# A change to a kernel

A Trainium2 kernel in raw Bass. Each change is traced through the code before it is run; then its result is given, and at the end why.

## The inputs

From the reference program:

~~~python
D_MODEL = 1024
BATCH = 1
SEQ = 512
DEPTH = 2
DEC_BATCH = 8
DEC_SEQ = 16
PAST_LEN = 128
CHUNK = 64
GROUP_W = D_MODEL // 4
HEAD_DIM = 64
N_HEADS_G = GROUP_W // HEAD_DIM
POOL_WINDOWS = (2, 4, 8, 16)
POOL_GW = GROUP_W // len(POOL_WINDOWS)
POOL_STATE = max(POOL_WINDOWS) - 1
CONV_W = 3
RWKV_DECAY_RANK = 32
RWKV_A_RANK = 32
RWKV_GATE_RANK = 64
RWKV_IN = 3 * GROUP_W + RWKV_DECAY_RANK + RWKV_A_RANK + RWKV_GATE_RANK
RWKV_SPLITS = (GROUP_W, 2 * GROUP_W, 3 * GROUP_W, 3 * GROUP_W + RWKV_DECAY_RANK,
               3 * GROUP_W + RWKV_DECAY_RANK + RWKV_A_RANK)
POOL_IN = GROUP_W
CONV_IN = 3 * GROUP_W
SB_IN = 3 * GROUP_W
PROJ_IN = POOL_IN + RWKV_IN + CONV_IN + SB_IN
PROJ_SPLITS = (POOL_IN, POOL_IN + RWKV_IN, POOL_IN + RWKV_IN + CONV_IN)
D_FF = 256 * ((8 * D_MODEL // 3 + 255) // 256)
Q_BLOCK = 128
RMS_EPS = 1e-6
GN_EPS = 64e-5
kernel_name = 'hybrid_stream_encoder_step'
_drawn_inputs = setup_inputs
def setup_inputs(seed: int = 0) -> dict:
    key = jax.random.key(seed)
    kk = jax.random.split(key, 32)
    L, D, G, H, N = DEPTH, D_MODEL, GROUP_W, N_HEADS_G, HEAD_DIM
    def nrm(i, shape, s):
        return jax.random.normal(kk[i], shape, jnp.float32) * s
    return {
        'x_prompt': nrm(0, (BATCH, SEQ, D), 1.0),
        'x_sample': nrm(1, (DEC_BATCH, DEC_SEQ, D), 1.0),
        'cache_sb_k': nrm(2, (L, DEC_BATCH, PAST_LEN, H, N), 1.0),
        'cache_sb_v': nrm(3, (L, DEC_BATCH, PAST_LEN, H, N), 1.0),
        'state_wkv': nrm(4, (L, DEC_BATCH, H, N, N), 0.5),
        'state_shift': nrm(5, (L, DEC_BATCH, RWKV_IN), 1.0),
        'state_conv': nrm(6, (L, DEC_BATCH, CONV_W - 1, G), 1.0),
        'state_pool': nrm(7, (L, DEC_BATCH, POOL_STATE, G), 1.0),
        'norm_g': 1.0 + nrm(8, (L, 6, D), 0.05),
        'ffn_w_gate': nrm(9, (L, 2, D, D_FF), D ** -0.5),
        'ffn_w_up': nrm(10, (L, 2, D, D_FF), D ** -0.5),
        'ffn_w_down': nrm(11, (L, 2, D_FF, D), D_FF ** -0.5),
        'w_in': nrm(12, (L, D, PROJ_IN), D ** -0.5),
        'w_out': nrm(13, (L, D, D), D ** -0.5),
        'pool_w': nrm(14, (L, len(POOL_WINDOWS), POOL_GW, POOL_GW), POOL_GW ** -0.5),
        'pool_scale': 1.0 + nrm(15, (L, G), 0.1),
        'rwkv_mu': jax.random.uniform(kk[16], (L, RWKV_IN), jnp.float32),
        'rwkv_w0': jax.random.uniform(kk[17], (L, G), jnp.float32, -6.0, -1.0),
        'rwkv_w2': nrm(18, (L, RWKV_DECAY_RANK, G), 0.1),
        'rwkv_a0': nrm(19, (L, G), 0.1),
        'rwkv_a2': nrm(20, (L, RWKV_A_RANK, G), 0.1),
        'rwkv_g2': nrm(21, (L, RWKV_GATE_RANK, G), RWKV_GATE_RANK ** -0.5),
        'rwkv_k_k': 1.0 + nrm(22, (L, G), 0.1),
        'rwkv_k_a': 1.0 + nrm(23, (L, G), 0.1),
        'rwkv_r_k': nrm(24, (L, H, N), 0.1),
        'rwkv_ln_w': 1.0 + nrm(25, (L, G), 0.05),
        'rwkv_ln_b': nrm(26, (L, G), 0.02),
        'conv_w': nrm(27, (L, CONV_W, G), CONV_W ** -0.5),
    }
def setup_inputs(seed=0):
    import zlib
    import numpy as np
    out = dict(_drawn_inputs(seed))
    spreads = {}
    factors = {'rwkv_ln_w': 3.159, 'rwkv_ln_b': 7.579}
    for name, (base, spread) in spreads.items():
        noise = np.random.default_rng([zlib.crc32(name.encode()), seed]).standard_normal(out[name].shape)
        drawn = base * np.exp(spread * noise) if base else spread * noise
        out[name] = __import__('jax').numpy.asarray(drawn.astype(out[name].dtype))
    for name, factor in factors.items():
        out[name] = (out[name] * factor).astype(out[name].dtype)
    return out
~~~

## The kernel

This version passes the check below. Parts that the changes do not touch are left out, as marked.

~~~python
import math
from contextlib import ExitStack
import concourse.bass as bass
from concourse import mybir
from concourse.alu_op_type import AluOpType as ALU
F32 = mybir.dt.float32
F32R = mybir.dt.float32r
ACT = mybir.ActivationFunctionType
P = 128
DEPTH, D, TP, NSTR, TS, PAST = 2, 1024, 512, 8, 16, 128
T = TP + NSTR * TS
TT = T // P
PT = TP // P
HALF = T // 2
DC = D // P
G = D // 4
GC = G // P
NH, HD = 4, 64
# ... lines 19 to 22 left out
RC = RWKV_IN // P
# ... lines 24 to 26 left out
CH = 64
NCH = P // CH
DECAY = math.exp(-0.5)
# ... lines 30 to 34 left out
W_TILES = W_RWKV + W_CONV + W_POOL + W_SB
NW = len(W_TILES)
# ... lines 37 to 46 left out
CON = {}
# ... lines 48 to 54 left out
def constants(np):
# ... lines 56 to 62 left out
    put("headones", (i // HD == j // HD) * 1.0)
    put("see_prompt", np.where(j < i, 0.0, -1e30))
    put("see_sample", np.where((j < i) & (i // TS == j // TS), 0.0, -1e30))
    tok = np.arange(T)
    put("reset", np.tile(np.where(tok < TP, tok % CH != 0, (tok - TP) % TS != 0) * 1.0, (P, 1)))
    win = np.array([[2, 8], [4, 16]])[np.arange(P) // 64]
    put("iw", 1.0 / win)
    put("icnt", 1.0 / np.minimum(win[:, :, None], np.arange(16)[None, None, :] + 1))
    for name, b in (("tri_prompt", CH), ("tri_sample", TS)):
        same = i // b == j // b
        put(name, np.stack([(i < j) & same, (i <= j) & same], 1) * 1.0)
    put("level1", ((i // 2 == j // 2) & (i > j)) * 1.0)
    put("levels", np.stack([(i // (2 * b) == j // (2 * b)) & (i // b < j // b) for b in (1, 2, 4, 8, 16, 32)], 1) * 1.0)
    put("rowmask", (i // TS == np.arange(NSTR)[None, :]) * 1.0)
# ... lines 77 to 82 stand in the diff
        sems = {}
        def sem(name):
            if name not in sems:
                sems[name] = es.enter_context(nc.semaphore(name))
            return sems[name]
        def sb(name, shape, dt=F32, stack=es):
            return stack.enter_context(nc.sbuf_tensor(name, shape, dt))
# ... lines 90 to 92 left out
        SCR = sb("scratch", [P, 2, T])
        ACC = sb("square_sums", [P, T])
        CONS = sb("consts", [P, KEPT])
# ... lines 96 to 101 left out
        scope = ExitStack()
        H = sb("h_split", [P, DC, 2, T], F32R, scope)
        scope.close()
        scope = ExitStack()
# ... lines 106 to 108 left out
        scope = ExitStack()
        HID = sb("hidden_split", [P, FT, 2, T], F32R, scope)
        scope.close()
        scope = ExitStack()
        IO = sb("token_rows", [P, TT, D], stack=scope)
        scope.close()
        scope = ExitStack()
# ... lines 116 to 118 left out
        XS = sb("xs", [P, RC, T], stack=mix)
        SBQ = sb("sb_qkv", [P, 6, T], stack=mix)
        CS = sb("decay_sum", [P, GC, T], stack=mix)
        CSP = sb("decay_sum_before", [P, GC, T], stack=mix)
        BA = sb("kk_a", [P, GC, T], stack=mix)
        KK = sb("kk", [P, GC, T], stack=mix)
        GA = sb("gate", [P, GC, T], stack=mix)
        BV = sb("bonus_v", [P, GC, T], stack=mix)
        scope = ExitStack()
# ... lines 128 to 138 left out
        scope = ExitStack()
        VT = sb("v_rows", [P, TT, G], stack=scope)
        VC = sb("v_cache", [P, NSTR, G], stack=scope)
        KC = sb("k_cache", [P, NSTR, G], stack=scope)
        KCT = sb("k_cacheT", [P, GC, NSTR, PAST], stack=scope)
        QM = sb("q_masked", [P, GC, NSTR * (P + TS)], stack=scope)
        KE = sb("keep", [P, 2, TP + 8], stack=scope)
        AT = sb("attnT", [P, 2, 4, P], stack=scope)
        scope.close()
        scope = ExitStack()
        LTG = sb("beta_scores", [P, NH, 2, P], stack=scope)
        KTG = sb("kappa_scores", [P, NH, 2, P], stack=scope)
        X = sb("inv", [P, NH, P], stack=scope)
        XTR = sb("invT", [P, NH, P], stack=scope)
# ... lines 153 to 160 stand in the diff
        RH = sb("rhs", [P, G], stack=scope)
        NU = sb("minus_u", [P, G], stack=scope)
        ST = sb("state_prompt", [P, GC, P], stack=scope)
        STS = sb("state_sample", [P, NSTR, GC, P], stack=scope)
        TRI = sb("triangles", [P, 2, P], stack=scope)
        LEV1 = sb("level1_mask", [P, P], stack=scope)
        LEV = sb("level_masks", [P, 6, P], stack=scope)
# ... lines 168 to 170 left out
        IDENT = CONS[:, CON["ident"][0]:CON["ident"][0] + P]
# ... lines 172 to 174 left out
        PS = es.enter_context(nc.psum_tensor("ps", [P, 8, 512], F32))
        PSF = PS[:].rearrange("p b n -> p (b n)")
# ... lines 177 to 194 left out
        EXPS = SCR[:].rearrange("p s t -> p (s t)")[:, 0:3 * G].rearrange("p (k g n) -> p k g n", k=3, g=GC)
# ... lines 196 to 200 left out
        def base(l, s, seg):
            return l * LAYER_BLOCKS[s] + (0, FFN_BLOCKS, FFN_BLOCKS + MIX_BLOCKS[s])[seg]
# ... lines 203 to 207 left out
        def _(sp):
# ... lines 209 to 228 left out
            with sp.Fori(0, DEPTH) as l:
# ... lines 230 to 245 left out
                for t, w in enumerate(W_TILES):
                    load_block(t % 2, (k0, k1)[t % 2] + t // 2, w_in_v[l, :, :, w * P:(w + 1) * P])
                    if t == 1:
                        sp.wait_ge(sem("y_added"), 1 + (l * 3 + 1) * DC)
                        sp.dma_start(STIN[0:NSTR, :], io["state_shift"][l]).then_inc(sem("state_loaded"), 16)
                        sp.dma_start(STIN2[0:2 * NSTR, 0:G], io["state_conv"][l].rearrange("b t n -> (b t) n")).then_inc(sem("state_loaded"), 16)
                        sp.dma_start(STIN2[0:POOL_ST * NSTR, G:2 * G], io["state_pool"][l].rearrange("b t n -> (b t) n")).then_inc(sem("state_loaded"), 16)
# ... lines 253 to 266 left out
                sp.dma_start(io["p_conv"][l, 0], OUTS[0:2, 896:896 + G]).then_inc(sem("tails_stored"), 16)
                sp.dma_start(io["s_conv"][l].rearrange("b t n -> (b t) n"), OUTS[2:2 + 2 * NSTR, 896:896 + G]).then_inc(sem("tails_stored"), 16)
                sp.dma_start(io["s_pool"][l].rearrange("b t n -> (b t) n"), OUTS[0:NSTR * POOL_ST, 1152:1152 + G]).then_inc(sem("tails_stored"), 16)
                sp.dma_start(io["p_pool"][l, 0], OUTS[0:POOL_ST, 1408:1408 + G]).then_inc(sem("tails_stored"), 16)
# ... lines 271 to 273 left out
                sp.wait_ge(sem("kv_out"), (l + 1) * TT)
                for src, a, b in ((KT, "p_sb_k", "s_sb_k"), (VT, "p_sb_v", "s_sb_v")):
                    sp.dma_start(io[a][l, 0].rearrange("(i p) h n -> p i (h n)", p=P), src[:, 0:PT, :]).then_inc(sem("kv_stored"), 16)
                    sp.dma_start(io[b][l].rearrange("b t h n -> (b t) (h n)"), src[:, PT, :]).then_inc(sem("kv_stored"), 16)
# ... lines 278 to 286 left out
                sp.wait_ge(sem("scores_masked"), l * TT + PT)
                at, n = CON["tri_sample"]
                sp.dma_start(TRI[:].rearrange("p a n -> p (a n)"), io["consts"][:, at:at + n]).then_inc(sem("sample_tri_loaded"), 16)
                sp.wait_ge(sem("prompt_state_out"), l + 1)
                for g in range(2):
                    for e in range(2):
                        sp.dma_start(io["p_wkv"][l, 0, 2 * g + e], ST[64 * e:64 * e + 64, g, 64 * e:64 * e + 64]).then_inc(sem("wkv_stored"), 16)
# ... lines 294 to 310 left out
            sp.wait_ge(sem("y_stored"), TT * 16)
# ... lines 312 to 314 left out
        def _(pool):
            def low(s, k):
                pool.wait_ge(sem(f"hi_ready{s}"), k + 2)
                nc.gpsimd.tensor_tensor(WSP[s][:, 1], RAW[s][:], WSP[s][:, 0].bitcast(F32), ALU.subtract).then_inc(sem(f"lo_ready{s}"), 1)
            for s in (0, 1):
                pool.sem_inc(sem(f"lo_ready{s}"), 1)
            with pool.Fori(0, DEPTH) as l:
                with pool.Fori(0, FFN_BLOCKS) as b:
                    low(0, base(l, 0, 0) + b)
                    low(1, base(l, 1, 0) + b)
                with pool.Fori(0, NW // 2) as b:
# ... lines 326 to 332 stand in the diff
                    low(0, base(l, 0, 2) + b)
                    low(1, base(l, 1, 2) + b)
        @block.scalar
        def _(act):
            A = nc.scalar.activation
            def round_weights(s, k):
                act.wait_ge(sem(f"raw_loaded{s}"), 16 * (k + 1))
                act.wait_ge(sem(f"block_used{s}"), k)
                A(WSP[s][:, 0], RAW[s][:], ACT.Copy).then_inc(sem(f"hi_ready{s}"), 1)
# ... lines 342 to 344 left out
            def prenorm(p):
                for c in range(DC):
                    act.wait_ge(sem("x_ready"), p * DC + c + 1)
# ... lines 348 to 351 left out
                A(COLS[:], PS[:, 7, 0:TT], ACT.Sqrt, bias=EPSC[:, 0:1], scale=1.0 / D).then_inc(sem("pre_root"), 1)
                for c in range(DC):
                    act.wait_ge(sem("h_full"), p * DC + c + 1)
                    A(H[:, c, 0, :], SCR[:, c % 2, :], ACT.Copy).then_inc(sem("h_hi"), 1)
# ... lines 356 to 366 left out
            def postnorm(p, half):
                act.wait_ge(sem("post_summed"), p + 1)
                four = 4.0 if half else 1.0
                A(COLS[:], PS[:, 7, 0:TT], ACT.Sqrt, bias=EPSC[:, 1:2] if half else EPSC[:, 0:1], scale=four / D).then_inc(sem("post_root"), 1)
            def ffn(l, f):
                n = l * 2 + f
                with act.Fori(0, FT // 2) as i:
                    for jj in (0, 1):
# ... lines 375 to 382 left out
                        A(HID[:, j, 0, :], HB, ACT.Copy).then_inc(sem("hidden_hi"), 1)
# ... lines 384 to 387 left out
            act.drain()
            nc.scalar.copy(EPSC[:, 2:3], EPSC[:, 0:1]).then_inc(sem("y_squares"), 1)
            act.drain()
# ... lines 391 to 395 left out
            with act.Fori(0, DEPTH) as l:
# ... lines 397 to 399 left out
                for t, w in enumerate(W_TILES):
# ... lines 401 to 403 left out
                    if w in W_RWKV or w in W_POOL:
# ... lines 405 to 408 left out
                        A(ds[:, c, :, pre:], src[:, 1, TP - HALF:HALF].rearrange("p (b t) -> p b t", b=NSTR), ACT.Copy).then_inc(sem("u_out"), 1)
                    else:
                        dst = SBQ[:, w - W_SB[0], :] if w in W_SB else CV[:, w - W_CONV[0], :]
                        A(halves(dst), src, ACT.Copy).then_inc(sem("u_out"), 1)
                    round_weights(t % 2, k + 1)
                    if t == DECAY_AT - 1:
# ... lines 415 to 417 left out
                        act.drain().then_inc(sem("gates_ready"), 1)
                    if t == DECAY_AT:
# ... lines 420 to 422 left out
                        act.drain().then_inc(sem("decay_ready"), 1)
                    if t == A_AT:
# ... lines 425 to 427 left out
                        act.drain().then_inc(sem("a_ready"), 1)
                    if t == GATE_AT:
# ... lines 430 to 432 left out
                        act.drain().then_inc(sem("gate_ready"), 1)
# ... lines 434 to 437 left out
                A(H[:, 4:6, 0, :], CV[:, 4:6, :], ACT.Copy).then_inc(sem("conv_hi"), 1)
# ... lines 439 to 441 left out
                act.drain().then_inc(sem("pool_hi"), 1)
                act.wait_ge(sem("attn_region"), l + 1)
                for i in range(TT):
                    act.wait_ge(sem("kv_turned"), l * TT + i + 1)
                    A(KT[:, i, :], PS[:, i % 2, 0:G], ACT.Copy)
                    A(VT[:, i, :], PS[:, i % 2, G:2 * G], ACT.Copy)
                    act.drain().then_inc(sem("kv_out"), 1)
                act.wait_ge(sem("kc_turned"), l + 1)
                A(KCT[:].rearrange("p g b n -> p (g b n)"), PSF[:, 1024:3072], ACT.Copy).then_inc(sem("kcT_out"), 1)
                def attnT_out(u):
# ... lines 452 to 454 left out
                    nb = (u // NH + 1) if u < PT * NH else 2
                    A(AT[:, u % 2, 0:nb, :], PS[:, 2 + u % 2, 0:nb * P].rearrange("p (b n) -> p b n", b=nb), ACT.Copy).then_inc(sem("attnT_out"), 1)
                for u in range(UNITS + 1):
                    if u < UNITS:
                        n = P * (u // NH + 1) if u < PT * NH else 2 * P
# ... lines 460 to 462 left out
                        A(KE[:, u % 2, 0:n], PS[:, u % 2, 0:n], ACT.Sigmoid, scale=-HD ** -0.5)
                        A(SIG[:, u % 2, 0:n], PS[:, u % 2, 0:n], ACT.Sigmoid, scale=HD ** -0.5)
                        act.drain().then_inc(sem("sig_ready"), 1)
                    if u >= 1:
                        attnT_out(u - 1)
                act.wait_ge(sem("attn_done"), (l + 1) * UNITS)
                A(H[:, 6:8, 0, 0:TP], PS[:, 4:6, :], ACT.Copy)
# ... lines 470 to 493 stand in the diff
                            A(NU[64 * c:64 * c + 64, :], PS[64 * c:64 * c + 64, 1, 0:G], ACT.Copy, scale=-1.0).then_inc(sem("u_done"), 1)
                    else:
                        act.wait_ge(sem("stateT_in"), l + 1)
                        A(STS[:].rearrange("p b g n -> p (b g n)"), PSF[:, 0:2048], ACT.Copy).then_inc(sem("stateT_out"), 1)
                        act.wait_ge(sem("state_rhs_in"), l + 1)
                        A(T1[:].rearrange("p h n -> p (h n)")[:, 0:G], PS[:, 4, 0:G], ACT.Copy).then_inc(sem("state_rhs_out"), 1)
                        act.wait_ge(sem("u_in"), l * (PT * NCH + 1) + PT * NCH + 1)
                        A(NU[:, :], PS[:, 1, 0:G], ACT.Copy, scale=-1.0).then_inc(sem("u_done"), 1)
                    act.wait_ge(sem("yr_in"), q + 1)
                    A(CSP[:, :, ts], PS[:, 2:4, 0:P], ACT.Copy).then_inc(sem("yr_out"), 1)
                    if tt == PT - 1:
                        act.wait_ge(sem("prompt_state_in"), l + 1)
                        A(ST[:], PS[:, 4, 0:G].rearrange("p (g n) -> p g n", g=2), ACT.Copy).then_inc(sem("prompt_state_out"), 1)
                    if sample:
                        act.wait_ge(sem("sample_state_in"), l + 1)
                        A(SBF[:, 0:2048], PSF[:, 0:2048], ACT.Copy).then_inc(sem("sample_state_out"), 1)
                act.wait_ge(sem("var_in"), l + 1)
                A(SCR[:].rearrange("p g (a n) -> p (g a) n", a=2), PS[:, 4:8, 0:HALF], ACT.Sqrt, bias=EPSC[:, 2:3], scale=1.0 / HD).then_inc(sem("var_root"), 1)
                act.wait_ge(sem("yr_ready"), l + 1)
                A(H[:, 2:4, 0, :], SCR[:], ACT.Copy).then_inc(sem("yr_hi"), 1)
# ... lines 514 to 517 left out
            for i in range(TT):
                act.wait_ge(sem("rows_in"), i + 1)
                A(IO[:, i, :], PSF[:, (i % 2) * 1024:(i % 2) * 1024 + 1024], ACT.Copy).then_inc(sem("out_rows"), 1)
        @block.vector
        def _(dve):
            V = nc.vector
            fence = dve.drain
            def prenorm(p):
# ... lines 526 to 528 left out
                def full(c):
                    V.scalar_tensor_tensor(out=SCR[:, c % 2, :], in0=XT[:, c, :], scalar=vec("norm_g", norm_index + c),
                                           in1=PSF[:, 2048:2048 + T], op0=ALU.mult, op1=ALU.mult).then_inc(sem("h_full"), 1)
# ... lines 532 to 539 left out
            def rstd_rows():
                V.reciprocal(COLS[:], COLS[:])
                fence()
                V.tensor_tensor(ACC[:].rearrange("p (i n) -> p i n", i=TT), IDENT.unsqueeze(1).broadcast_to([P, TT, P]),
                                COLS[:].unsqueeze(2).broadcast_to([P, TT, P]), ALU.mult).then_inc(sem("diagonals"), 1)
# ... lines 545 to 555 left out
            def postnorm(p, Y=Y):
# ... lines 557 to 559 left out
                for c in range(DC):
# ... lines 561 to 564 left out
                    fence().then_inc(sem("x_ready"), 1)
# ... lines 566 to 593 left out
            fence().then_inc(sem("x_ready"), DC)
            with dve.Fori(0, DEPTH) as l:
# ... lines 596 to 638 left out
                R_, K_, V_ = XS[:, 0:2, :], XS[:, 2:4, :], XS[:, 4:6, :]
# ... lines 640 to 702 left out
                for g in range(GC):
# ... lines 704 to 712 left out
                    for e in range(2):
                        pr = slice(64 * e, 64 * e + 64)
# ... lines 715 to 718 left out
                    for e in range(2):
                        pr = slice(64 * e, 64 * e + 64)
# ... lines 721 to 756 left out
                V.tensor_tensor(H[:, 6:8, 1, 0:TP], PS[:, 4:6, :], H[:, 6:8, 0, 0:TP].bitcast(F32), ALU.subtract)
                V.tensor_tensor(H[:, 6:8, 1, TP:T], PS[:, 6:8, 0:P], H[:, 6:8, 0, TP:T].bitcast(F32), ALU.subtract)
                fence()
                dve.wait_ge(sem("kv_stored"), (l + 1) * 4 * 16)
                V.memset(SN.rearrange("p b g n -> p (b g n)"), 0.0)
                V.memset(AR[:], 0.0)
                V.memset(ST[:], 0.0)
                V.memset(RH[:], 0.0)
# ... lines 765 to 818 stand in the diff
                            r = slice(64 * c, 64 * c + 64)
                            dve.wait_ge(sem("rhs_in"), l * (PT * NCH + 1) + tt * NCH + c + 1)
                            V.tensor_tensor(RH[r, :], PS[r, 0, 0:G], MVS[r, :], ALU.add).then_inc(sem("rhs_ready"), 1)
                            dve.wait_ge(sem("state_in"), l * PT * NCH + tt * NCH + c + 1)
# ... lines 823 to 829 stand in the diff
                        dve.wait_ge(sem("rhs_in"), l * (PT * NCH + 1) + PT * NCH + 1)
                        V.tensor_tensor(RH[:], PS[:, 0, 0:G], MVS[:], ALU.add).then_inc(sem("rhs_ready"), 1)
                        dve.wait_ge(sem("u_done"), l * (PT * NCH + 1) + PT * NCH + 1)
                        for h in range(NH):
                            g, e = h // 2, h % 2
                            pr = slice(64 * e, 64 * e + 64)
                            if h:
                                dve.wait_ge(sem("sample_delta"), l * NH + h)
                            rows = ROWM[:].unsqueeze(2).broadcast_to([P, NSTR, HD])
                            V.tensor_tensor(NM[:, 0], NU[:, h * HD:(h + 1) * HD].unsqueeze(1).broadcast_to([P, NSTR, HD]), rows, ALU.mult)
                            V.tensor_tensor(NM[:, 1], TOK[:, 2, h * HD:(h + 1) * HD].unsqueeze(1).broadcast_to([P, NSTR, HD]), rows, ALU.mult)
# ... lines 841 to 853 stand in the diff
                fence()
                V.tensor_tensor(SCR[:], CSP[:], CSP[:], ALU.mult)
                fence().then_inc(sem("centred"), 1)
                dve.wait_ge(sem("var_root"), l + 1)
                V.reciprocal(SCR[:], SCR[:])
                fence()
                V.tensor_tensor(SCR[:], SCR[:], CSP[:], ALU.mult)
# ... lines 861 to 882 left out
        def _(pe):
            MM = nc.tensor.matmul
            def turn(out, in_):
                return nc.tensor.transpose(out, in_, IDENT[0:in_.shape[0], 0:in_.shape[0]])
# ... lines 887 to 951 left out
            with pe.Fori(0, DEPTH) as l:
# ... lines 953 to 1017 left out
                for i in range(TT):
                    if i >= 2:
                        pe.wait_ge(sem("kv_out"), l * TT + i - 1)
# ... lines 1021 to 1029 left out
                def scores(u):
                    i, h = u // NH, u % NH
                    pr, g = slice(64 * (h % 2), 64 * (h % 2) + 64), h // 2
# ... lines 1033 to 1054 left out
                def values(u):
                    i, h = u // NH, u % NH
                    pr, g = slice(64 * (h % 2), 64 * (h % 2) + 64), h // 2
                    hc = slice(h * HD, (h + 1) * HD)
# ... lines 1059 to 1068 left out
                pe.wait_ge(sem("kv_out"), (l + 1) * TT)
# ... lines 1070 to 1079 left out
                pe.wait_ge(sem("rule_region"), l + 1)
                pe.wait_ge(sem("attn_hi"), l + 1)
                def heads():
                    for h in range(NH):
                        yield h, h // 2, h % 2, slice(h * HD, (h + 1) * HD), slice(64 * (h % 2), 64 * (h % 2) + 64)
                for tt in range(TT):
                    q = l * TT + tt
# ... lines 1087 to 1127 stand in the diff
                            if n:
                                pe.wait_ge(sem("state_ready"), l * PT * NCH + n)
                            for g in range(GC):
                                end = MM(PS[r, 0, g * P:(g + 1) * P], AF[:, g, r], ST[:, g, :], start=True, stop=True)
# ... lines 1132 to 1137 stand in the diff
                            end.then_inc(sem("u_in"), 1)
# ... lines 1139 to 1146 stand in the diff
                        end.then_inc(sem("yr_in"), 1)
                        if tt == PT - 1:
                            pe.wait_ge(sem("state_ready"), (l + 1) * PT * NCH)
                            for g in range(GC):
                                end = turn(PS[:, 4, g * P:(g + 1) * P], ST[:, g, :])
                            end.then_inc(sem("prompt_state_in"), 1)
                    else:
                        pe.wait_ge(sem("wkv_loaded"), (l + 1) * 4 * 16)
                        for b in range(NSTR):
                            for g in range(GC):
                                at = (b * GC + g) * P
                                end = turn(PSF[:, at:at + P], SN[:, b, g, :])
# ... lines 1159 to 1175 left out
                        pe.wait_ge(sem("rhs_ready"), l * (PT * NCH + 1) + PT * NCH + 1)
# ... lines 1177 to 1179 left out
                        pe.wait_ge(sem("u_done"), l * (PT * NCH + 1) + PT * NCH + 1)
# ... lines 1181 to 1183 left out
                        for h, g, e, hc, pr in heads():
                            gc = slice(g * P, (g + 1) * P)
                            pe.wait_ge(sem("spread_u"), l * NH + h + 1)
                            MM(PS[:, 4 + h, :], TOK[:, 0, gc], NM[:, 0].rearrange("p b n -> p (b n)"), start=True, stop=False)
                            MM(PS[:, 4 + h, :], TOK[:, 1, gc], NM[:, 1].rearrange("p b n -> p (b n)"), start=False, stop=True).then_inc(sem("sample_delta"), 1)
                        pe.wait_ge(sem("sample_states"), l + 1)
                        pe.wait_ge(sem("yr_out"), q + 1)
# ... lines 1191 to 1196 left out
                head_sums(CSP, 0).then_inc(sem("mean_in"), 1)
# ... lines 1198 to 1208 left out
            pe.wait_ge(sem("x_ready"), (DEPTH * 3 + 1) * DC)
# ... lines 1210 to 1244 left out
~~~

## The check

Each version is built for the chip and then run in the instruction-level simulator with its race detector on. The run must end, and the outputs must be finite and agree with the reference within bounds. A version can fail by a data race, a semaphore race, a deadlock, NaN or inf, wrong values, a read of memory that it has not written, or a refusal by the build. The simulator fills memory that was never written with NaN and refuses most reads of bytes that still belong to an earlier tile.

## Change 1, to the kernel above

~~~diff
--- before.py
+++ after.py
@@ -77,6 +77,10 @@
     return t
 SAMPLE_LEVELS, PROMPT_LEVELS = 3, 5
 UNITS = (PT + 1) * NH
+def levels_before(l, tt):
+    return l * (PT * PROMPT_LEVELS + SAMPLE_LEVELS) + tt * PROMPT_LEVELS
+def inner_levels_before(l, tt):
+    return l * (PT * (PROMPT_LEVELS - 1) + SAMPLE_LEVELS - 1) + tt * (PROMPT_LEVELS - 1)
 def build(nc, io):
     es = ExitStack()
     with es:
@@ -153,8 +157,9 @@
         NT = sb("level_blocks", [P, 2, NH, P], stack=scope)
         T1 = sb("level_product", [P, NH, P], stack=scope)
         AR = sb("alpha_rho_by_head", [P, 2, GC, 2, P], stack=scope)
-        AF = sb("alpha", [P, GC, P], stack=scope)
-        RF = sb("rho", [P, GC, P], stack=scope)
+        AFS = sb("alpha", [P, 2, GC, P], stack=scope)
+        RFS = sb("rho", [P, 2, GC, P], stack=scope)
+        PCS = sb("chunk_decay", [P, 2, GC, NSTR], stack=scope)
         BK = sb("beta_kappa", [P, 2, GC, P], stack=scope)
         TOK = sb("beta_kappa_v_rows", [P, 3, G], stack=scope)
         MVS = sb("mv", [P, G], stack=scope)
@@ -326,7 +331,18 @@
                     low(0, base(l, 0, 1) + b)
                     low(1, base(l, 1, 1) + b)
                 low(0, base(l, 0, 1) + NW // 2)
-                with pool.Fori(0, DC // 2) as b:
+                low(1, base(l, 1, 1) + NW // 2)
+                low(0, base(l, 0, 1) + (NW + 1) // 2)
+                for tt in range(TT):
+                    q = l * TT + tt
+                    nlev = SAMPLE_LEVELS if tt == PT else PROMPT_LEVELS
+                    lev0 = levels_before(l, tt)
+                    pool.wait_ge(sem("lt_ready"), q + 1)
+                    for v in range(1, nlev):
+                        if v >= 2:
+                            pool.wait_ge(sem("t1_in1"), lev0 + v - 1)
+                        nc.gpsimd.tensor_tensor(NT[:, v % 2], LTG[:, :, 0, :], LEV[:, v + 1, :].unsqueeze(1).broadcast_to([P, NH, P]), ALU.mult).then_inc(sem("blocks_ready"), 1)
+                with pool.Fori(1, DC // 2) as b:
                     low(0, base(l, 0, 1) + (NW + 1) // 2 + b)
                     low(1, base(l, 1, 1) + NW // 2 + b)
                 with pool.Fori(0, FFN_BLOCKS) as b:
@@ -470,24 +486,27 @@
                 A(H[:, 6:8, 0, TP:T], PS[:, 6:8, 0:P], ACT.Copy)
                 act.drain().then_inc(sem("attn_hi"), 1)
                 act.wait_ge(sem("rule_region"), l + 1)
+                def exps(tt):
+                    ts = slice(tt * P, (tt + 1) * P)
+                    A(EXPS[:, 0], CS[:, :, ts], ACT.Exp, scale=-DECAY)
+                    A(EXPS[:, 1], CS[:, :, ts], ACT.Exp, scale=DECAY)
+                    A(EXPS[:, 2], CSP[:, :, ts], ACT.Exp, scale=-DECAY)
+                    act.drain().then_inc(sem("exps_ready"), 1)
+                exps(0)
                 for tt in range(TT):
                     q = l * TT + tt
                     sample = tt == PT
                     ts = slice(tt * P, (tt + 1) * P)
-                    if tt:
-                        act.wait_ge(sem("rule_tile_done"), q)
-                    A(EXPS[:, 0], CS[:, :, ts], ACT.Exp, scale=-DECAY)
-                    A(EXPS[:, 1], CS[:, :, ts], ACT.Exp, scale=DECAY)
-                    A(EXPS[:, 2], CSP[:, :, ts], ACT.Exp, scale=-DECAY)
-                    act.drain().then_inc(sem("exps_ready"), 1)
                     act.wait_ge(sem("scores_in"), q + 1)
                     A(TOK[:, 0:2, :], PS[:, 5, :].rearrange("p (k n) -> p k n", k=2), ACT.Copy)
                     A(TOK[:, 2, :], PS[:, 6, 0:G], ACT.Copy)
                     act.drain().then_inc(sem("rows_ready"), 1)
-                    nlev = SAMPLE_LEVELS if sample else PROMPT_LEVELS
-                    for v in range(nlev):
-                        act.wait_ge(sem("product_in"), l * (PT * PROMPT_LEVELS + SAMPLE_LEVELS) + tt * PROMPT_LEVELS + v + 1)
-                        A(T1[:].rearrange("p h n -> p (h n)"), PS[:, 4, :], ACT.Copy).then_inc(sem("product_out"), 1)
+                    if not sample:
+                        exps(tt + 1)
+                    for v in range(SAMPLE_LEVELS if sample else PROMPT_LEVELS):
+                        for a in (0, 1):
+                            act.wait_ge(sem(f"t1_in{a}"), levels_before(l, tt) + v + 1)
+                            A(T1[:, 2 * a:2 * a + 2, :], PS[:, 4 + 2 * a, 0:256].rearrange("p (h n) -> p h n", h=2), ACT.Copy).then_inc(sem(f"t1_out{a}"), 1)
                     if not sample:
                         for c in range(NCH):
                             act.wait_ge(sem("u_in"), l * (PT * NCH + 1) + tt * NCH + c + 1)
@@ -765,54 +784,71 @@
                 V.memset(NU[:], 0.0)
                 fence().then_inc(sem("rule_region"), 1)
                 dve.wait_ge(sem("masks_loaded"), (l + 1) * 4 * 16)
-                for tt in range(TT):
-                    q = l * TT + tt
-                    sample = tt == PT
+                def operands(tt):
                     ts = slice(tt * P, (tt + 1) * P)
-                    dve.wait_ge(sem("exps_ready"), q + 1)
+                    dve.wait_ge(sem("exps_ready"), l * TT + tt + 1)
                     EP, EN, EPP = EXPS[:, 0], EXPS[:, 1], EXPS[:, 2]
-                    V.tensor_tensor(AF[:], EPP, KK[:, :, ts], ALU.mult)
-                    V.tensor_tensor(RF[:], EP, R_[:, :, ts], ALU.mult)
+                    per = TS if tt == PT else CH
+                    n = P // per
+                    AF, RF, PC = AFS[:, tt % 2], RFS[:, tt % 2], PCS[:, tt % 2]
                     V.tensor_tensor(BK[:, 0], EN, BA[:, :, ts], ALU.mult)
                     V.tensor_tensor(BK[:, 1], EN, K_[:, :, ts], ALU.mult)
+                    V.tensor_tensor(AF, EPP, KK[:, :, ts], ALU.mult)
+                    V.tensor_tensor(RF, EP, R_[:, :, ts], ALU.mult)
+                    V.tensor_copy(PC[:, :, 0:n], EP.rearrange("p g (c n) -> p g c n", n=per)[:, :, :, per - 1])
                     fence()
                     for e in range(2):
                         pr = slice(64 * e, 64 * e + 64)
                         V.tensor_copy(AR[pr, e, :, 0, :], AF[pr])
                         V.tensor_copy(AR[pr, e, :, 1, :], RF[pr])
-                    per = TS if sample else CH
-                    last = EP.rearrange("p g (c n) -> p g c n", n=per)[:, :, :, per - 1:per]
                     for k in range(2):
                         V.tensor_tensor(BP[:, k].rearrange("p g (c n) -> p g c n", n=per), BK[:, k].rearrange("p g (c n) -> p g c n", n=per),
-                                        last.broadcast_to([P, GC, P // per, per]), ALU.mult)
+                                        PC[:, :, 0:n].unsqueeze(3).broadcast_to([P, GC, n, per]), ALU.mult)
                     fence().then_inc(sem("operands"), 1)
+                operands(0)
+                for tt in range(TT):
+                    q = l * TT + tt
+                    sample = tt == PT
+                    ts = slice(tt * P, (tt + 1) * P)
+                    AF, RF, PC = AFS[:, tt % 2], RFS[:, tt % 2], PCS[:, tt % 2]
+                    nlev = SAMPLE_LEVELS if sample else PROMPT_LEVELS
+                    lev0, inner0 = levels_before(l, tt), inner_levels_before(l, tt)
                     dve.wait_ge(sem("scores_in"), q + 1)
                     if sample:
                         dve.wait_ge(sem("sample_tri_loaded"), (l + 1) * 16)
                     tri = TRI[:].rearrange("p a n -> p (a n)").unsqueeze(1).broadcast_to([P, NH, 2 * P])
+                    def by_head(ap):
+                        return ap.rearrange("p (h n) -> p h n", n=P)
+                    def every_head(ap, n=NH):
+                        return ap.unsqueeze(1).broadcast_to([P, n, P])
                     V.tensor_tensor(LTG[:].rearrange("p h a n -> p h (a n)"), PSF[:, 0:1024].rearrange("p (h n) -> p h n", h=NH), tri, ALU.mult)
+                    V.tensor_tensor(X[:], by_head(PS[:, 4, :]), every_head(LEV1[:]), ALU.mult)
+                    fence().then_inc(sem("lt_ready"), 1)
+                    V.tensor_tensor(NT[:, 0], LTG[:, :, 0, :], every_head(LEV[:, 1, :]), ALU.mult)
+                    V.tensor_tensor(XTR[:], LTG[:, :, 0, :], every_head(LEV[:, 0, :]), ALU.mult)
+                    fence()
+                    for a in (0, 1):
+                        hs = slice(2 * a, 2 * a + 2)
+                        V.tensor_tensor(X[:, hs], every_head(IDENT, 2), X[:, hs], ALU.subtract).then_inc(sem(f"x_ready{a}"), 1)
+                    for a in (0, 1):
+                        hs = slice(2 * a, 2 * a + 2)
+                        V.tensor_tensor(XTR[:, hs], every_head(IDENT, 2), XTR[:, hs], ALU.subtract).then_inc(sem(f"xt_ready{a}"), 1)
+                    dve.wait_ge(sem("kappa_scores_in"), q + 1)
                     V.tensor_tensor(KTG[:].rearrange("p h a n -> p h (a n)"), PSF[:, 1024:2048].rearrange("p (h n) -> p h n", h=NH), tri, ALU.mult)
-                    V.tensor_tensor(X[:], PS[:, 4, :].rearrange("p (h n) -> p h n", h=NH), LEV1[:].unsqueeze(1).broadcast_to([P, NH, P]), ALU.mult)
                     fence().then_inc(sem("scores_masked"), 1)
-                    idb = IDENT.unsqueeze(1).broadcast_to([P, NH, P])
-                    def level(v):
-                        return LEV[:, v, :].unsqueeze(1).broadcast_to([P, NH, P])
-                    V.tensor_tensor(XTR[:], LTG[:, :, 0, :], level(0), ALU.mult)
-                    V.tensor_tensor(NT[:, 1], LTG[:, :, 0, :], level(1), ALU.mult)
-                    fence()
-                    V.tensor_tensor(X[:], idb, X[:], ALU.subtract)
-                    V.tensor_tensor(XTR[:], idb, XTR[:], ALU.subtract)
-                    fence().then_inc(sem("inverse"), 1)
-                    nlev = SAMPLE_LEVELS if sample else PROMPT_LEVELS
                     for v in range(nlev):
-                        if v + 1 < nlev:
-                            V.tensor_tensor(NT[:, v % 2], LTG[:, :, 0, :], level(v + 2), ALU.mult)
-                        dve.wait_ge(sem("update_in"), l * (PT * PROMPT_LEVELS + SAMPLE_LEVELS) + tt * PROMPT_LEVELS + v + 1)
-                        V.tensor_tensor(XTR[:], XTR[:], PS[:, 5, :].rearrange("p (h n) -> p h n", h=NH), ALU.subtract)
-                        if v + 1 < nlev:
-                            V.tensor_tensor(X[:], X[:], PS[:, 6, :].rearrange("p (h n) -> p h n", h=NH), ALU.subtract)
-                        fence().then_inc(sem("inverse"), 1)
-                    V.tensor_copy(MVS[:], PS[:, 7, 0:G])
+                        for a in (0, 1):
+                            hs = slice(2 * a, 2 * a + 2)
+                            if v + 1 < nlev:
+                                dve.wait_ge(sem(f"x_update_in{a}"), inner0 + v + 1)
+                                V.tensor_tensor(X[:, hs], X[:, hs], by_head(PS[:, 4 + 2 * a, 256:512]), ALU.subtract).then_inc(sem(f"x_ready{a}"), 1)
+                            dve.wait_ge(sem(f"xt_update_in{a}"), lev0 + v + 1)
+                            V.tensor_tensor(XTR[:, hs], XTR[:, hs], by_head(PS[:, 5 + 2 * a, 0:256]), ALU.subtract).then_inc(sem(f"xt_ready{a}"), 1)
+                        if v == 0:
+                            dve.wait_ge(sem("mv_in"), q + 1)
+                            V.tensor_copy(MVS[:], PS[:, 0, G:2 * G])
+                        if v == 1 and not sample:
+                            operands(tt + 1)
                     fence()
                     if not sample:
                         for c in range(NCH):
@@ -823,7 +859,7 @@
                             for g in range(GC):
                                 for e in range(2):
                                     pr = slice(64 * e, 64 * e + 64)
-                                    V.scalar_tensor_tensor(out=ST[pr, g, pr], in0=ST[pr, g, pr], scalar=EP[pr, g, 64 * c + 63:64 * c + 64],
+                                    V.scalar_tensor_tensor(out=ST[pr, g, pr], in0=ST[pr, g, pr], scalar=PC[pr, g, c:c + 1],
                                                            in1=PS[pr, 4, g * P + 64 * e:g * P + 64 * e + 64], op0=ALU.mult, op1=ALU.add)
                             fence().then_inc(sem("state_ready"), 1)
                     else:
@@ -841,13 +877,13 @@
                             fence().then_inc(sem("spread_u"), 1)
                             dve.wait_ge(sem("sample_delta"), l * NH + h + 1)
                             sv = STS[pr, :, g, pr]
-                            pc = EP.rearrange("p g (b t) -> p g b t", b=NSTR)[pr, g, :, TS - 1:TS].broadcast_to([64, NSTR, HD])
+                            pc = PC[pr, g, :].unsqueeze(2).broadcast_to([64, NSTR, HD])
                             V.tensor_tensor(sv, sv, pc, ALU.mult)
                             fence()
                             V.tensor_tensor(sv, sv, PS[pr, 4 + h, :].rearrange("p (b n) -> p b n", b=NSTR), ALU.add)
                             fence()
                         fence().then_inc(sem("sample_states"), 1)
-                    fence().then_inc(sem("rule_tile_done"), 1)
+                    fence()
                 dve.wait_ge(sem("mean_in"), l + 1)
                 flat = lambda a: a.rearrange("p g (a n) -> p (g a) n", a=2)
                 V.scalar_tensor_tensor(out=flat(CSP[:]), in0=PS[:, 0:4, 0:HALF], scalar=-1.0 / HD, in1=flat(CSP[:]), op0=ALU.mult, op1=ALU.add)
@@ -1087,41 +1123,57 @@
                     sample = tt == PT
                     ts = slice(tt * P, (tt + 1) * P)
                     nlev = SAMPLE_LEVELS if sample else PROMPT_LEVELS
-                    lev0 = l * (PT * PROMPT_LEVELS + SAMPLE_LEVELS) + tt * PROMPT_LEVELS
+                    lev0, inner0 = levels_before(l, tt), inner_levels_before(l, tt)
+                    AF, RF = AFS[:, tt % 2], RFS[:, tt % 2]
                     pe.wait_ge(sem("operands"), q + 1)
-                    if tt:
-                        pe.wait_ge(sem("yr_out"), q)
-                    if sample:
-                        pe.wait_ge(sem("prompt_state_out"), l + 1)
-                    for h, g, e, hc, pr in heads():
-                        MM(PSF[:, h * 256:h * 256 + 256], BK[:, 0, g, :], AR[:, e, g, :, :].rearrange("p a n -> p (a n)"), start=True, stop=True)
-                        MM(PSF[:, 1024 + h * 256:1280 + h * 256], BK[:, 1, g, :], AR[:, e, g, :, :].rearrange("p a n -> p (a n)"), start=True, stop=True)
-                        MM(PS[:, 4, h * P:(h + 1) * P], AR[:, e, g, 0, :], BK[:, 0, g, :], start=True, stop=True)
                     for k in range(2):
                         for g in range(GC):
                             turn(PS[:, 5, (2 * k + g) * P:(2 * k + g + 1) * P], BP[:, k, g, :])
                     for g in range(GC):
-                        end = turn(PS[:, 6, g * P:(g + 1) * P], XS[:, 4 + g, ts])
+                        turn(PS[:, 6, g * P:(g + 1) * P], XS[:, 4 + g, ts])
+                    for h, g, e, hc, pr in heads():
+                        MM(PSF[:, h * 256:h * 256 + 256], BK[:, 0, g, :], AR[:, e, g, :, :].rearrange("p a n -> p (a n)"), start=True, stop=True)
+                    if sample:
+                        pe.wait_ge(sem("prompt_state_out"), l + 1)
+                    elif tt:
+                        pe.wait_ge(sem("state_ready"), l * PT * NCH + tt * NCH)
+                    for h, g, e, hc, pr in heads():
+                        end = MM(PS[:, 4, h * P:(h + 1) * P], AR[:, e, g, 0, :], BK[:, 0, g, :], start=True, stop=True)
                     end.then_inc(sem("scores_in"), 1)
+                    if tt:
+                        pe.wait_ge(sem("yr_out"), q)
+                    for h, g, e, hc, pr in heads():
+                        end = MM(PSF[:, 1024 + h * 256:1280 + h * 256], BK[:, 1, g, :], AR[:, e, g, :, :].rearrange("p a n -> p (a n)"), start=True, stop=True)
+                    end.then_inc(sem("kappa_scores_in"), 1)
                     pe.wait_ge(sem("rows_ready"), q + 1)
-                    pe.wait_ge(sem("scores_masked"), q + 1)
-                    for h, g, e, hc, pr in heads():
-                        MM(PS[:, 7, hc], KTG[:, h, 0, :], TOK[:, 2, hc], start=True, stop=True)
-                    for h, g, e, hc, pr in heads():
-                        MM(PS[pr, 2 + g, 0:P], TOK[:, 2, hc], KTG[:, h, 1, :], start=True, stop=False, skip_group_check=True)
                     for v in range(nlev):
-                        pe.wait_ge(sem("inverse"), lev0 + q + v + 1)
-                        for h, g, e, hc, pr in heads():
-                            end = MM(PS[:, 4, h * P:(h + 1) * P], NT[:, (v + 1) % 2, h, :], X[:, h, :], start=True, stop=True)
-                        end.then_inc(sem("product_in"), 1)
-                        pe.wait_ge(sem("product_out"), lev0 + v + 1)
-                        for h, g, e, hc, pr in heads():
-                            end = MM(PS[:, 5, h * P:(h + 1) * P], T1[:, h, :], XTR[:, h, :], start=True, stop=True)
-                        if v + 1 < nlev:
+                        if v:
+                            pe.wait_ge(sem("blocks_ready"), inner0 + v)
+                        for a in (0, 1):
+                            pe.wait_ge(sem(f"x_ready{a}"), lev0 + v + 1)
+                            for h in (2 * a, 2 * a + 1):
+                                end = MM(PS[:, 4 + 2 * a, (h % 2) * P:(h % 2 + 1) * P], NT[:, v % 2, h, :], X[:, h, :], start=True, stop=True)
+                            end.then_inc(sem(f"t1_in{a}"), 1)
+                        if v == 0:
+                            pe.wait_ge(sem("scores_masked"), q + 1)
                             for h, g, e, hc, pr in heads():
-                                end = MM(PS[:, 6, h * P:(h + 1) * P], XTR[:, h, :], T1[:, h, :], start=True, stop=True)
-                        end.then_inc(sem("update_in"), 1)
-                    pe.wait_ge(sem("inverse"), lev0 + q + nlev + 1)
+                                end = MM(PS[:, 0, G + h * HD:G + (h + 1) * HD], KTG[:, h, 0, :], TOK[:, 2, hc], start=True, stop=True)
+                            end.then_inc(sem("mv_in"), 1)
+                            if not sample:
+                                for h, g, e, hc, pr in heads():
+                                    MM(PS[pr, 2 + g, 0:P], TOK[:, 2, hc], KTG[:, h, 1, :], start=True, stop=False, skip_group_check=True)
+                        for a in (0, 1):
+                            pe.wait_ge(sem(f"t1_out{a}"), lev0 + v + 1)
+                            pe.wait_ge(sem(f"xt_ready{a}"), lev0 + q + v + 1)
+                            if v + 1 < nlev:
+                                for h in (2 * a, 2 * a + 1):
+                                    end = MM(PS[:, 4 + 2 * a, 256 + (h % 2) * P:256 + (h % 2 + 1) * P], XTR[:, h, :], T1[:, h, :], start=True, stop=True)
+                                end.then_inc(sem(f"x_update_in{a}"), 1)
+                            for h in (2 * a, 2 * a + 1):
+                                end = MM(PS[:, 5 + 2 * a, (h % 2) * P:(h % 2 + 1) * P], T1[:, h, :], XTR[:, h, :], start=True, stop=True)
+                            end.then_inc(sem(f"xt_update_in{a}"), 1)
+                    for a in (0, 1):
+                        pe.wait_ge(sem(f"xt_ready{a}"), lev0 + q + nlev + 1)
                     if not sample:
                         for c in range(NCH):
                             r, n = slice(64 * c, 64 * c + 64), tt * NCH + c
@@ -1132,6 +1184,9 @@
                             end.then_inc(sem("rhs_in"), 1)
                             for g in range(GC):
                                 MM(PS[:, 2 + g, r], ST[:, g, :], RF[:, g, r], start=False, stop=False, skip_group_check=True)
+                            for g in range(GC):
+                                gc = slice(g * P, (g + 1) * P)
+                                MM(PS[:, 4, gc], TOK[r, 1, gc], TOK[r, 2, gc], start=g == 0, stop=False, skip_group_check=True)
                             pe.wait_ge(sem("rhs_ready"), l * (PT * NCH + 1) + n + 1)
                             for h, g, e, hc, pr in heads():
                                 end = MM(PS[r, 1, hc], XTR[:, h, r], RH[:, hc], start=True, stop=True)
@@ -1139,8 +1194,7 @@
                             pe.wait_ge(sem("u_done"), l * (PT * NCH + 1) + n + 1)
                             for g in range(GC):
                                 gc = slice(g * P, (g + 1) * P)
-                                MM(PS[:, 4, gc], TOK[r, 0, gc], NU[r, gc], start=True, stop=False)
-                                end = MM(PS[:, 4, gc], TOK[r, 1, gc], TOK[r, 2, gc], start=False, stop=True)
+                                end = MM(PS[:, 4, gc], TOK[r, 0, gc], NU[r, gc], start=False, stop=True, skip_group_check=True)
                             end.then_inc(sem("state_in"), 1)
                             for h, g, e, hc, pr in heads():
                                 end = MM(PS[pr, 2 + g, r], NU[:, hc], LTG[:, h, 1, r], start=False, stop=True, skip_group_check=True)
~~~

### Trace

1. Hunks, in order.
- Helpers `levels_before` and `inner_levels_before`.
- `AFS`, `RFS` get two slots; `PCS` [P,2,2,8] is new.
- Pool: `low(1, NW//2)` and `low(0, (NW+1)//2)` move ahead of a new block writer for `NT`; the later loop starts at 1.
- Scalar: `exps(tt+1)` is hoisted, `rule_tile_done` is dropped, and `T1` is copied by halves from banks 4 and 6.
- Vector: `operands(tt)` function, per-pair `x_ready{a}`/`xt_ready{a}`, `MVS` from bank 0 columns 256:512, `PC` replaces `EP`.
- Tensor: reordered scores, pair-wise levels in banks 4-7, `mv_in`, and the state product split around `rhs_ready`.

2. Space and names. `AFS` and `RFS` add 1024 bytes each and `PCS` 128: 2176 bytes per partition in one scope. The full total cannot be formed from the printed lines. Sixteen semaphore names come and five go. `x_ready0` is distinct from `x_ready`.

3. Pool weight order. PROJ_IN is 2688, so NW = 21. The first loop gives s0 blocks 0..9 and s1 0..9, then s0 10. New: s1 10, s0 11, then b = 1..3 gives s0 12..14 and s1 11..13. The set and per-slot order are unchanged. Could Pool stall before the rule on a block not yet rounded? `round_weights(t % 2, k + 1)` at t=19 and t=20 rounds s1 10 and s0 11 before attention. Could the rule starve a later weight block? Scalar issues its remaining w_out work after the rule in its own stream, so delaying s0 12 on Pool adds no circular wait in the printed lines.

4. Counts, l=0. PT=4, prompt levels 5, sample 3. Tile 0: `x_ready0` gets 1 initial plus 4 updates = 5, and PE waits 1..5. Tile 1 has lev0=5 and waits 6. Sample: lev0=20, increments 1+2=3, waits 21..23. `xt_ready` gains 6 per prompt tile: tile 1 waits 5+1+0+1=7, its first increment. Its final wait is 5+1+5+1=12, correct. `x_update_in` gains 4 per tile against `inner0+v+1`; `blocks_ready` gains 4 against `inner0+v`. In layer 1, lev0=23 and inner0=18, matching 4*5+3 and 4*4+2. `t1_in`, `t1_out` and `xt_update_in` gain `nlev` each. All agree.

5. `NT` slots. v=0 uses slot 0 with LEV 1, from Vector, fenced before `x_ready`. Pool writes v=1 to slot 1 after `lt_ready`, v=2 to slot 0 after `t1_in1` reaches lev0+1 (both pairs of v=0 done), and v=4 to slot 0 after lev0+4, i.e. v=3, by which time PE has passed v=2. Can the next tile's Vector write of slot 0 or `LTG` meet Pool's last read or write? PE waited `blocks_ready` for v=4 before its matmuls, and `scores_in` of the next tile follows them; Vector waits on that. Each Pool op works on its own partitions, all operands are SBUF. Closed by `dve.wait_ge(sem("scores_in"), q + 1)`.

6. Exps hoist. `exps(tt+1)` overwrites `EXPS` after Scalar waited `scores_in` q+1. Vector's reads of `EXPS` ended in the fence of `operands` that PE awaited. Does anything read `EP` later? State update and sample decay now read `PC`, two-slotted. Scalar reads `CSP` of tile tt+1 before `yr_out` writes it. For tt=3 this makes the sample exps; in the sample none follow.

7. `operands(tt+1)` at v==1 rewrites `BK`, `AR`, `BP`. Their PE readers precede `kappa_scores_in`, which Vector already waited. `AFS` slot (tt+1)%2 was read in tile tt-1, before the `scores_in` of tile tt. `PC` is copied, fenced, then used for `BP`; n is 2 or 8, within NSTR=8. The wait for `exps_ready` is met because Scalar runs exps before the levels.

8. PE tile start. Turns to banks 5 and 6 precede `yr_out`. Last users of those banks: xt of pair 0 and t1/x of pair 1, read by Vector and Scalar; PE passed both final `xt_ready` waits and `t1_out`. Banks 0 and 1: RH and NU reads closed by `rhs_ready`, `u_done`. Bank 4: `state_ready` l*8+tt*2, or `prompt_state_out` for the sample. Banks 2 and 3: `yr_out` q.

9. Levels. Bank 6 t1 waits for `rows_ready`, covering Scalar's read of banks 5 and 6. Pair 0: t1 in bank 4 columns 0:256, Scalar copies, PE waits `t1_out0`, then writes columns 256:512, Vector reads, and the next t1 waits `x_ready0`. So no two engines hold bank 4 together. Banks 5 and 7 alternate on `xt_ready{a}`. `T1` halves are rewritten only after the next `t1_in`, later than the readers. The updates carry no fence of their own between v and v+1 on Vector, and the Trainium skill (VectorE: DVE Perf Modes) warns that the DRAIN after every DVE op does not make a same-engine read-after-write safe. Here `x_ready` → PE → `x_update_in` supplies the semaphore path; XTR likewise.

10. `mv` in bank 0. PE waits `scores_masked`, so Vector's reads of banks 0-3 are complete. Vector copies `MVS` before its later `xt_ready` increments. rhs matmuls and the sample's turns come after the final `xt_ready`. The closing `fence()` covers the `MVS` read in RH. Skipping the sample's first product in banks 2 and 3 loses nothing surviving: the printed turns overwrite PSF 0:2048 afterwards. The sample's own output lines are left out.

11. State product. g=0 uses `start=True`, g=1 `start=False`, then both NU products `start=False`. By the PSUM page of the Trainium skill, the first clears the bank's bits over the written quadrants, so g=1 finds them clear and overwrites; NU then adds. No other starting matmul touches bank 4 between. For c=1, the `state_ready` wait at n>0 covers Vector's read of c=0, and also separates row tiles 0 and 64.

12. Removed `rule_tile_done`. Besides `EXPS` it guarded `TOK`: Scalar now rewrites it after `scores_in` q+1, behind PE's readers. `TRI` reload still waits `scores_masked`, after both LTG and KTG reads. Wait cycle check for tile 0: x_ready → t1 → kappa mask → mv → t1_out → updates; each producer runs without needing a later item.

13. Weighing. No count, bank or slot fault appears in the printed lines. The riskiest new access is Pool's cross-engine `NT`/`LTG` use, closed by `t1_in1`, `blocks_ready` and `scores_in`. Residual risk sits in the unformed space total and the left-out sample lines. The forecast is a pass.

Verdict before the run: it passes the check (chance of passing: 87 in 100).

### Result

The version passed the check.

## Why change 1 passed

A near version failed with a data race:

~~~text
PsumBankConflict: PSUM bank conflict (core 0): PE WRITE(ps) and the earlier DVE READ(ps) both use PSUM bank 4, partitions 0-31, and nothing orders them: the earlier instruction is DVE instruction #363 and engine PE is only synchronized with DVE instructions through #360.
[cut]
~~~

From that version to this one (the hunks that bear on the fault; 2 others are left out):

~~~diff
--- before.py
+++ after.py
@@ -1126,18 +1127,23 @@
                     AF, RF = AFS[:, tt % 2], RFS[:, tt % 2]
                     pe.wait_ge(sem("operands"), q + 1)
-                    if tt:
-                        pe.wait_ge(sem("yr_out"), q)
-                    if sample:
-                        pe.wait_ge(sem("prompt_state_out"), l + 1)
-                    for h, g, e, hc, pr in heads():
-                        MM(PSF[:, h * 256:h * 256 + 256], BK[:, 0, g, :], AR[:, e, g, :, :].rearrange("p a n -> p (a n)"), start=True, stop=True)
-                        MM(PSF[:, 1024 + h * 256:1280 + h * 256], BK[:, 1, g, :], AR[:, e, g, :, :].rearrange("p a n -> p (a n)"), start=True, stop=True)
-                        MM(PS[:, 4, h * P:(h + 1) * P], AR[:, e, g, 0, :], BK[:, 0, g, :], start=True, stop=True)
                     for k in range(2):
                         for g in range(GC):
                             turn(PS[:, 5, (2 * k + g) * P:(2 * k + g + 1) * P], BP[:, k, g, :])
                     for g in range(GC):
-                        end = turn(PS[:, 6, g * P:(g + 1) * P], XS[:, 4 + g, ts])
+                        turn(PS[:, 6, g * P:(g + 1) * P], XS[:, 4 + g, ts])
+                    for h, g, e, hc, pr in heads():
+                        MM(PSF[:, h * 256:h * 256 + 256], BK[:, 0, g, :], AR[:, e, g, :, :].rearrange("p a n -> p (a n)"), start=True, stop=True)
+                    if sample:
+                        pe.wait_ge(sem("prompt_state_out"), l + 1)
+                    elif tt:
+                        pe.wait_ge(sem("state_ready"), l * PT * NCH + tt * NCH)
+                    for h, g, e, hc, pr in heads():
+                        end = MM(PS[:, 4, h * P:(h + 1) * P], AR[:, e, g, 0, :], BK[:, 0, g, :], start=True, stop=True)
                     end.then_inc(sem("scores_in"), 1)
+                    if tt:
+                        pe.wait_ge(sem("yr_out"), q)
+                    for h, g, e, hc, pr in heads():
+                        end = MM(PSF[:, 1024 + h * 256:1280 + h * 256], BK[:, 1, g, :], AR[:, e, g, :, :].rearrange("p a n -> p (a n)"), start=True, stop=True)
+                    end.then_inc(sem("kappa_scores_in"), 1)
                     pe.wait_ge(sem("rows_ready"), q + 1)
                     for v in range(nlev):
~~~

The change moves `operands(tt + 1)` to `v == 1`, ahead of the tile's state updates on the vector engine. In the passing kernel the `operands` increment followed the previous tile's state updates, so `pe.wait_ge(sem("operands"), q + 1)` also ordered bank 4. After the change it no longer does.

For prompt tiles after the first, `pe.wait_ge(sem("state_ready"), l * PT * NCH + tt * NCH)` now keeps that order before the matmuls into `PS[:, 4, ...]`. For the sample tile, `prompt_state_out` follows `state_ready` through the prompt-state turn.

The near version had only `yr_out` there, plus `prompt_state_out` for the sample. `yr_out` reports the scalar copy of banks 2 and 3 and says nothing of the last chunk's vector reads of bank 4. Its message names a PE write and an earlier DVE read of bank 4, partitions 0-31, with #363 unsynchronized and order known through #360. The pair is likely the next tile's score matmul and a last-chunk `scalar_tensor_tensor` with `in1=PS[pr, 4, ...]`. #360 is likely the `RH` add.

The deciding rule is the PSUM page of the Trainium skill: two engines on one bank and quadrant at once collide. The message applies it to this pair.

On a chip. No chip run of this version is shown, and a pass in the simulator leaves that open.

The trace in hindsight. Step 8 decided it: it names "Bank 4: `state_ready` l*8+tt*2, or `prompt_state_out` for the sample".

Step 5 is false in "v=4 to slot 0 after lev0+4, i.e. v=3". The code waits for `lev0 + v - 1`, which is lev0+3: both pairs' products for v=2 are done. Slot 0 was last read at v=2, so the order still holds.

Step 3 rests on left-out scalar lines for "remaining w_out work" and for block index `k`. Step 2's space total and the left-out sample lines were open. The pass settles that the build had room and that those lines hold in the simulator. The recounts in steps 2, 4 and 7 agree.

To carry over. When a producer's increment is hoisted ahead of other work on its engine, list every PSUM bank read that the old wait also ordered, and find the wait that now covers each before the next matmul into that bank.
